# A change to a kernel

A Trainium2 kernel in raw Bass. Each change is traced through the code before it is run; then its result is given, and at the end why.

## The inputs

From the reference program:

~~~python
D_MODEL = 1024
BATCH = 1
SEQ = 256
DEPTH = 2
D_MLSTM = D_MODEL
N_MLSTM_HEADS = 4
MLSTM_HEAD_DIM = D_MLSTM // N_MLSTM_HEADS
D_CONV = D_MODEL
N_CONV_GROUPS = 8
D_MIX = D_MLSTM + D_CONV
D_IN_PROJ = 2 * D_MLSTM + 2 * D_CONV
MLSTM_CONV_K = 4
CONFORMER_CONV_K = 31
CHUNK = 128
D_FF = 4 * D_MODEL
N_ADA = 6
EPS = 1e-6
DEPTH_2 = 1
MEM_LEN = 256
RMS_EPS = 1e-6
NEG_INF = -1e30
FORCE = 1e6
POOL_WINDOWS = (2, 4, 8, 16)
POOL_GROUPS = len(POOL_WINDOWS)
POOL_GROUP_DIM = D_MODEL // 8
POOL_WIDTH = POOL_GROUPS * POOL_GROUP_DIM
NSA_HEADS = 16
NSA_KV_HEADS = 4
NSA_GROUP = NSA_HEADS // NSA_KV_HEADS
HEAD_DIM = 64
NSA_WIDTH = NSA_HEADS * HEAD_DIM
KV_WIDTH = NSA_KV_HEADS * HEAD_DIM
CMP_LEN = 32
CMP_STRIDE = 16
SEL_BLOCK = 64
N_SELECT = 16
WINDOW = 512
NSA_Q_BLOCK = 64
X_HEADS = 4
X_HEAD_DIM = 128
X_WIDTH = X_HEADS * X_HEAD_DIM
N_BUCKETS = 32
MAX_DISTANCE = 128
PEER_HEADS = 8
N_KEYS = 128
N_EXPERTS = N_KEYS * N_KEYS
PEER_QDIM = 256
PEER_HALF = PEER_QDIM // 2
def setup_inputs(seed=0):
    out = dict(first_inputs(seed))
    for name, value in second_inputs(seed + 1).items():
        if name != "x":
            out[name + "_2"] = value
    return out
def setup_inputs(seed=0):
    import zlib
    import numpy as np
    out = dict(_drawn_inputs(seed))
    spreads = {}
    factors = {'b_conv_m': 5.224,
     'g_mh': 3.716,
     'b_dw': 3.966,
     'g_cn': 2.967,
     'b_cn': 8.0,
     'pe_k_2': 64.0,
     'g_mem_2': 8.0,
     'g_ffn_2': 5.874,
     'rel_bias_2': 3.061,
     'pool_scale_2': 3.895}
    for name, (base, spread) in spreads.items():
        noise = np.random.default_rng([zlib.crc32(name.encode()), seed]).standard_normal(out[name].shape)
        drawn = base * np.exp(spread * noise) if base else spread * noise
        out[name] = __import__('jax').numpy.asarray(drawn.astype(out[name].dtype))
    for name, factor in factors.items():
        out[name] = (out[name] * factor).astype(out[name].dtype)
    return out
~~~

## The kernel

This version passes the check below. Parts that the changes do not touch are left out, as marked.

~~~python
from contextlib import ExitStack
import concourse.bass as bass
import numpy as np
from concourse import mybir
ALU = mybir.AluOpType
ACT = mybir.ActivationFunctionType
AX = mybir.AxisListType
F32 = mybir.dt.float32
U32 = mybir.dt.uint32
P = 128
T = 256
D = 1024
CT = D // P
DEPTH = 2
# ... lines 15 to 28 left out
B_CONV_M, G_MH, B_DW, G_CN, B_CN = 80, 88, 96, 104, 112
W_DW, W_CONV = 120, 368
NPC = 400
NH, G, R, HD = 16, 4, 4, 64
N_BUCKETS = 32
CMP_LEN, CMP_STRIDE = 32, 16
NCMP = (T - CMP_LEN) // CMP_STRIDE + 1
# ... lines 36 to 52 left out
def weight_jobs():
    jobs = []
# ... lines 55 to 68 stand in the diff
    jobs += [(f"x_out{j}", 2, 0) for j in range(2)]
    jobs += [(f"w_o{j}", 2, 0) for j in range(4)]
    jobs += [(f"peer_q{j}", 2, 0) for j in range(1, PH)]
    return jobs
# ... lines 73 to 148 left out
def build_program(nc, a, out):
    ctx = ExitStack()
    with ctx:
        def sb(name, shape, dt=F32):
            return ctx.enter_context(nc.sbuf_tensor(name, shape, dt))
        ring = sb("ring", [P, RING, SLOT])
        xT = sb("xT", [P, CT, T])
        hT = sb("hT", [P, CT, T])
# ... lines 157 to 163 left out
        U = cut(8192).rearrange("p (c t) -> p c t", t=T)
# ... lines 165 to 171 left out
        def piece(lo, n):
            return region[:, lo:lo + n]
# ... lines 174 to 179 left out
        q2T = piece(12288, 2048).rearrange("p (c t) -> p c t", t=T)
        cmpT = piece(14336, 1024).rearrange("p (m c t) -> p m c t", m=2, t=T)
        oxT = piece(14336, 1024).rearrange("p (c t) -> p c t", t=T)
        kselT = piece(15360, 1024).rearrange("p (m c t) -> p m c t", m=2, t=T)
# ... lines 184 to 196 stand in the diff
        blk = tmp[:, :, :].rearrange("p c t -> p (c t)")[:, 0:1920].rearrange("p (m g c i) -> p m g c i", m=2, g=2, i=CMP_LEN)
        win = [tmp[:, 0:4, :], tmp[:, 4:8, :]]
        qpT = piece(0, 4096).rearrange("p (c t) -> p c t", t=T)
        subT = piece(30720, 2048).rearrange("p (c t) -> p c t", t=P)
# ... lines 201 to 225 left out
        ident = sb("ident", [P, P])
        ones = sb("ones", [P, P])
        eps_col = sb("eps_col", [P, 1])
# ... lines 229 to 250 left out
        wgn = small_piece(0, 384).rearrange("p (k n) -> p k n", k=CT)
        bgate = small_piece(448, 96).rearrange("p (s n) -> p s n", s=2)
        has = sb("has", [P, 1])
        cmpc = small_piece(384, 60).rearrange("p (m g c) -> p m g c", m=2, g=2)
        cmp_rows = small_piece(3072, 256, 2 * NCMP)
        vc = small_piece(544, 256, NCMP).rearrange("p (g e) -> p g e", g=2)
# ... lines 257 to 263 stand in the diff
        top_i = small_piece(256, 64).bitcast(U32).rearrange("p (c k) -> p c k", k=TOPK)
# ... lines 265 to 277 left out
        pj = [ctx.enter_context(nc.psum_tensor(f"pj{i}", [P, 2, T], F32)) for i in range(2)]
        st = ctx.enter_context(nc.psum_tensor("st", [P, CT, T], F32))
        ms = [ctx.enter_context(nc.psum_tensor(f"ms{i}", [P, 2, T], F32)) for i in range(2)]
        sems = {}
        def sem(name):
            if name not in sems:
                sems[name] = ctx.enter_context(nc.semaphore(name))
            return sems[name]
        ring_full = [sem(f"ring_full{i}") for i in range(RING)]
        jobs = weight_jobs()
        job_at = {j: n for n, j in enumerate(jobs)}
        full_at = []
# ... lines 290 to 301 stand in the diff
                    MERGE_BANKS += [banks % 2, (banks + 1) % 2]
                    banks += 2
                elif name[:7] == "nsa_out":
                    MERGE_BANKS.append(banks % 2)
# ... lines 306 to 314 left out
        def _(sp):
# ... lines 316 to 330 left out
            for n, (name, l, j) in enumerate(jobs):
                if n >= RING:
                    sp.wait_ge(sem("slot_used"), n - RING + 1)
# ... lines 334 to 336 left out
            sp.wait_ge(sem("slot_used"), len(jobs))
# ... lines 338 to 378 left out
            pool.dma_start(wgn[:, :, :], a["wgn"]).then_inc(sem("wgn_in"), 16)
# ... lines 380 to 388 left out
            pool.wait_ge(sem("memT_ready"), 1)
# ... lines 390 to 413 left out
        def _(pe):
            bank = 0
            emptied = {"proj_drained": 0, "merge_drained": 0}
            emptied_at = []
            def take_bank(by="proj_drained", other=False):
                nonlocal bank
                if bank >= 2 and not other:
                    pe.wait_ge(sem(emptied_at[bank - 2][0]), emptied_at[bank - 2][1])
                emptied[by] += 1
                emptied_at.append((by, emptied[by]))
                bank += 1
                return pj[(bank - 1) % 2]
            def ring_slot(job):
                n = job_at[job]
                pe.wait_ge(ring_full[n % RING], full_at[n])
                return ring[:, n % RING, :]
# ... lines 430 to 435 left out
            def spread_x():
                nonlocal spreads
# ... lines 438 to 452 stand in the diff
                    pe.wait_ge(sem("x_squared"), c + 1)
# ... lines 454 to 456 left out
            def wide_tile(job, m, b):
                w = ring_slot(job).rearrange("p (k n) -> p k n", n=256)
                for k in range(CT):
                    i = nc.tensor.matmul(b[:, m, :], w[:, k, P * m:P * m + P], hT[:, k, :], start=(k == 0), stop=(k == CT - 1))
                if m == 1:
                    i.then_inc(sem("slot_used"), 1)
            def wide(name, l, js, first_wait=None):
                if first_wait is not None:
                    banks = [take_bank(), take_bank()]
                    ws = [ring_slot((name, l, j)).rearrange("p (k n) -> p k n", n=256) for j in js[:2]]
                    for k in range(CT):
                        pe.wait_ge(sem("h_ready"), first_wait + k + 1)
                        for w, b in zip(ws, banks):
                            for m in range(2):
                                i = nc.tensor.matmul(b[:, m, :], w[:, k, P * m:P * m + P], hT[:, k, :], start=(k == 0 and m == 0), stop=(k == CT - 1 and m == 1))
                            if k == CT - 1:
                                i.then_inc(sem("slot_used"), 1)
                    js = js[2:]
                for j in js:
                    b = take_bank()
                    for m in range(2):
                        wide_tile((name, l, j), m, b)
            for l in range(DEPTH):
                wide("w_in", l, W_IN_ORDER[:10], 16 * l)
                pe.wait_ge(sem("wqkv_in"), 16 * (l + 1))
                pe.wait_ge(sem("proj_drained"), bank)
# ... lines 483 to 499 left out
                for s in range(2):
                    for hp in range(2):
                        b = take_bank()
                        for h in range(2):
                            for d in range(2):
                                c = 2 * (2 * hp + h) + d
                                i = nc.tensor.matmul(b[:, h, :], U[:, c, P * s:P * s + P], wqkv[:, 2, c, :],
# ... lines 507 to 512 stand in the diff
                pe.wait_ge(sem("wvg_kept"), l + 1)
                n = 0
                for m, src in enumerate((U, qT, kT)):
# ... lines 516 to 519 left out
                            i = nc.tensor.matmul(ms[0][0:2 * H, 0, :], w, src[:, c, :], start=(n == 0), stop=(n == 23))
                            n += 1
# ... lines 522 to 528 stand in the diff
                i.then_inc(sem("r_turned"), 1)
                for h in range(H):
# ... lines 531 to 562 left out
                for c in range(CT):
                    if c % 2 == 0:
# ... lines 565 to 574 stand in the diff
                        if j == 0 and half:
# ... lines 576 to 579 left out
                    if half:
                        i.then_inc(sem("slot_used"), 1)
# ... lines 582 to 602 left out
                for j in range(8):
                    if j < len(begun):
                        b = begun[j]
                    else:
# ... lines 607 to 623 stand in the diff
                    if j % 2 == 0:
                        b = take_bank()
                    for k in range(16):
# ... lines 627 to 633 stand in the diff
                w = second_slot(name).rearrange("p (k n) -> p k n", k=k_tiles)
                b = take_bank(by)
                for n, m in enumerate(tiles):
                    for k in range(k_tiles):
                        i = nc.tensor.matmul(b[:, n, :], w[:, k, P * m:P * m + P], src[:, k, :], start=(k == 0), stop=(k == k_tiles - 1))
                if last:
                    i.then_inc(sem("slot_used"), 1)
                else:
                    i.then_inc(sem("half_slot"), 1)
            def tokens(name, src):
                w = second_slot(name).rearrange("p (k n) -> p k n", k=CT)
                b = take_bank()
                for n in range(2):
                    for k in range(CT):
                        i = nc.tensor.matmul(b[:, n, :], src[:, k, P * n:P * n + P], w[:, k, :], start=(k == 0), stop=(k == CT - 1))
                i.then_inc(sem("slot_used"), 1)
            firsts = [(second_slot(name).rearrange("p (k n) -> p k n", k=CT), take_bank()) for name in ("kcmp", "vcmp")]
            for k in range(CT):
                pe.wait_ge(sem("h_ready"), 4 * CT + k + 1)
                for w, b in firsts:
                    for m in range(2):
                        i = nc.tensor.matmul(b[:, m, :], w[:, k, P * m:P * m + P], hT[:, k, :], start=(k == 0 and m == 0), stop=(k == CT - 1 and m == 1))
                    if k == CT - 1:
                        i.then_inc(sem("slot_used"), 1)
            for j in range(4):
                w = second_slot(f"q{j}").rearrange("p (k r n) -> p k r n", k=CT, r=2)
                b = take_bank()
                for r in range(2):
                    for k in range(CT):
                        i = nc.tensor.matmul(b[:, r, :], w[:, k, r, :], hT[:, k, :], start=(k == 0), stop=(k == CT - 1))
                i.then_inc(sem("slot_used"), 1)
            columns("ksel", hT)
# ... lines 666 to 677 stand in the diff
                for i_ in range(CMP_LEN):
                    i = nc.tensor.matmul(ms[1][0:2 * NCMP, 0, P * m:P * m + P], blk[:, m, :, :, i_], wcmp[m][:, i_, :],
                                         start=(i_ == 0), stop=(i_ == CMP_LEN - 1))
            i.then_inc(sem("cmp_made"), 1)
            columns("qx0", hT)
            pe.wait_ge(sem("cmp_kept"), 1)
# ... lines 684 to 698 stand in the diff
                    pe.wait_ge(sem("scores_kept"), u)
                if g == "x":
                    for h in range(XH):
                        i = nc.tensor.matmul(st[:, h, :], qxT[:, h, P * s:P * s + P], kxT[:, h, :], start=True, stop=True)
                    i.then_inc(sem("scores2_made"), 1)
                    return
                gp, lo, n = g // 2, HD * (g % 2), P * (s + 1)
                for m in range(2):
                    for r in range(R):
                        nc.tensor.matmul(st[:, R * m + r, 0:n], q2T[lo:lo + HD, R * gp + r, P * s:P * s + P], kselT[lo:lo + HD, m, gp, 0:n],
                                         start=True, stop=True)
                for r in range(R):
# ... lines 711 to 716 stand in the diff
                pe.wait_ge(sem("probs_ready"), u + 1)
                for m in range(1 if g == "x" else 2):
# ... lines 719 to 729 left out
            def values(u):
# ... lines 731 to 742 left out
                for hf in range(2):
                    o = b[HD * hf:HD * hf + HD, 0, :].rearrange("p (a t) -> p a t", a=2)
                    for m in range(2):
                        for j in range(s + 1):
                            nc.tensor.matmul(o, v2[:, m, j, HD * g:HD * g + HD], probsT[:, m, j, hf:R:2, :], start=(m == 0 and j == 0), stop=False)
# ... lines 748 to 756 stand in the diff
                    pe.wait_ge(sem("pooled"), 1)
                    for m in range(2):
                        b = take_bank()
# ... lines 760 to 762 left out
                elif name[:8] == "pool_out":
                    pe.wait_ge(sem("mix_kept"), 1)
                    columns(name, poolT, by="merge_drained", k_tiles=4, last=False)
                    columns(name, poolT, by="merge_drained", k_tiles=4, tiles=(2, 3))
                elif name[:7] == "nsa_out":
                    pe.wait_ge(sem("o_kept"), 2 * G)
                    columns(name, oT, by="merge_drained")
# ... lines 770 to 780 left out
            for j in range(2):
                columns(f"x_out{j}", oxT, by="merge_drained", k_tiles=4, last=False)
                columns(f"x_out{j}", oxT, by="merge_drained", k_tiles=4, tiles=(2, 3))
# ... lines 784 to 798 left out
                            i.then_inc(sem("slot_used"), 1)
                        else:
                            pe.wait_ge(sem("acc_made"), 2)
                            pe.sem_inc(sem("slot_used"), 1)
# ... lines 803 to 838 left out
                i.then_inc(sem("slot_used"), 1)
# ... lines 840 to 872 left out
        def _(act):
            steps = 0
            def link(i):
                nonlocal steps
                steps += 1
                i.then_inc(sem("act_step"), 1)
                act.wait_ge(sem("act_step"), steps)
            norms = 0
            bank = 0
# ... lines 882 to 888 left out
            def norm_pair(n):
                act.wait_ge(sem("sums_kept"), n + 1)
                nc.scalar.activation(y_inv, y_sum, ACT.Sqrt, bias=eps_col[:, 0:1], scale=1.0 / D).then_inc(sem("y_std"), 1)
                act.wait_ge(sem("y_inv_ready"), n + 1)
                for s in range(2):
                    i = nc.scalar.activation(y_diag[:, P * s:P * s + P], ident[:, :], ACT.Copy, scale=y_inv[:, s:s + 1])
                i.then_inc(sem("y_diag_ready"), 1)
                std_x()
# ... lines 897 to 899 left out
            for c in range(CT):
                nc.scalar.activation(tmp[:, c, :], xT[:, c, :], ACT.Square).then_inc(sem("x_squared"), 1)
# ... lines 902 to 904 left out
            def drain(dst, func, n=2, job=None, other=None):
                nonlocal bank, qkv
                if job:
                    act.wait_ge(sem("slot_used"), job_at[job] + 1)
                else:
                    qkv += 1
                    act.wait_ge(sem("qkv_made"), qkv)
                i = nc.scalar.activation(dst, (other or pj[bank % 2])[:, 0:n, :], func)
                i.then_inc(sem("proj_drained"), 1)
                bank += 1
                return i
            h_tiles = 0
            def finish_h(l, shift):
                nonlocal h_tiles
                for c in range(CT):
                    h_tiles += 1
                    act.wait_ge(sem("h_scaled"), h_tiles)
                    nc.scalar.activation(hT[:, c, :], hT[:, c, :], ACT.Identity, bias=modc[:, l, shift + c:shift + c + 1]).then_inc(sem("h_ready"), 1)
            def drain_y(l, which, c, job, other=None):
                nonlocal bank
                n = 2 * l + which - 2
                act.wait_ge(sem("slot_used"), job_at[job] + 1)
                src = (other or pj[bank % 2])[:, 0, :]
                nc.scalar.activation(y[:, c, :], src, ACT.Copy, scale=mod_scale[:, l, which, c:c + 1]).then_inc(sem("y_kept"), 1)
                if c > 1:
                    act.wait_ge(sem("y_summed"), CT * n + c)
                nc.scalar.activation(y_sq if c else y_acc, src, ACT.Square).then_inc(sem("proj_drained"), 1)
# ... lines 932 to 942 stand in the diff
                for s in range(2):
                    for hp in range(2):
                        drain(vtok[:, s, 512 * hp:512 * hp + 512].rearrange("p (a t) -> p a t", a=2), ACT.Copy)
                drain_u(l, W_IN_ORDER[10:12])
                for h in range(H):
                    act.wait_ge(sem("conv_m_ready"), H * l + h + 1)
                    nc.scalar.activation(xc[:, 2 * h:2 * h + 2, :], xc[:, 2 * h:2 * h + 2, :], ACT.Silu).then_inc(sem("xc_ready"), 1)
                    if h:
                        drain(qT[:, 2 * h - 2:2 * h, :], ACT.Copy)
                drain(qT[:, 6:8, :], ACT.Copy)
                for h in range(H):
                    drain(kT[:, 2 * h:2 * h + 2, :], ACT.Copy)
                act.wait_ge(sem("gates_made"), l + 1)
                nc.scalar.activation(gates[:, :], ms[0][0:2 * H, 0, :], ACT.Identity, bias=bg[:, 0:1]).then_inc(sem("gates_kept"), 1)
                act.wait_ge(sem("qkv_made"), 12 * (l + 1))
                act.wait_ge(sem("fg_moved"), l + 1)
                link(nc.scalar.activation(fgr[:, 0, :], ms[0][0:H, 1, :], ACT.Copy))
# ... lines 960 to 968 stand in the diff
                    hn = l * H + h
# ... lines 970 to 972 left out
                    nc.scalar.copy(en_b[:, :], ms[0][:, 1, :]).then_inc(sem("en_kept"), 1)
# ... lines 974 to 976 left out
                    if h < 3:
                        drain_u(l, [5 + h])
                for h in range(H):
                    act.wait_ge(sem("hm_centred"), H * l + h + 1)
# ... lines 981 to 986 stand in the diff
                act.wait_ge(sem("var_made"), 2 * l + 2)
                nc.scalar.activation(vrow, ms[0][0:CT, 0, :], ACT.Sqrt, bias=eps_col[0:CT, 0:1], scale=1.0 / P).then_inc(sem("var_std"), 1)
                for c in range(CT):
                    if c % 2 == 0:
                        act.wait_ge(sem("gn_scaled"), 4 * l + c // 2 + 1)
                    nc.scalar.activation(U[:, 16 + c, :], U[:, 16 + c, :], ACT.Silu, bias=pc[:, l, B_CN + c:B_CN + c + 1],
                                         scale=pc[:, l, G_CN + c:G_CN + c + 1]).then_inc(sem("mix_ready"), 1)
                for c in range(CT):
                    if c == 0:
                        act.wait_ge(sem("mod_kept"), 2 if l == 0 else 5)
# ... lines 997 to 1021 stand in the diff
            def drain2(dst, name, func=ACT.Copy, shape=None):
                nonlocal bank
                act.wait_ge(sem("slot_used"), job_at[(name, 2, 0)] + 1)
                src = pj[bank_of()][:, :, :]
                if shape:
                    src = src.rearrange("p a t -> p (a t)")
                bank += 1
                return nc.scalar.activation(dst, src, func).then_inc(sem("proj_drained"), 1)
            merged_banks = 0
            def bank_of():
                return (bank + merged_banks) % 2
            drain2(cmpT[:, 0], "kcmp")
            drain2(cmpT[:, 1], "vcmp")
            act.wait_ge(sem("proj_drained"), bank)
            act.sem_inc(sem("cmpT_kept"), 1)
            for j in range(4):
                drain2(q2T[:, 2 * j:2 * j + 2, :], f"q{j}")
            act.wait_ge(sem("bias_out"), 16)
            drain2(kselT[:, 0], "ksel")
# ... lines 1041 to 1064 stand in the diff
                if name[:2] == "gm":
                    j = int(name[2:])
                    drain2(gm[:, 2 * j:2 * j + 2, :], name, ACT.Sigmoid)
                elif name == "mix":
                    for m in range(2):
# ... lines 1070 to 1073 left out
                        i.then_inc(sem("proj_drained"), 1)
                        bank += 1
                    act.wait_ge(sem("proj_drained"), bank)
                    act.sem_inc(sem("mix_kept"), 1)
# ... lines 1078 to 1081 left out
                else:
                    j = int(name[4:])
                    drain2(poolT[:, 2 * j:2 * j + 2, :], name)
                    if j == 1:
                        act.wait_ge(sem("proj_drained"), bank)
                        act.sem_inc(sem("pool_kept"), 1)
# ... lines 1088 to 1110 left out
                        nc.scalar.copy(probsT[:, m, j].rearrange("p r t -> p (r t)"), pj[bank_of()][:, :, :].rearrange("p a t -> p (a t)")).then_inc(sem("proj_drained"), 1)
# ... lines 1112 to 1115 left out
                    nc.scalar.copy(pcmpT[0:nb, :, :].rearrange("p r t -> p (r t)"), pj[bank_of()][0:nb, :, :].rearrange("p a t -> p (a t)")).then_inc(sem("proj_drained"), 1)
                    bank += 1
                act.wait_ge(sem("proj_drained"), bank)
# ... lines 1119 to 1129 left out
                i.then_inc(sem("proj_drained"), 1)
                bank += 1
                act.wait_ge(sem("proj_drained"), bank)
# ... lines 1133 to 1139 left out
                act.wait_ge(sem("slot_used"), job_at[(f"peer_q{j}", 2, 0)] + 1)
                nc.scalar.copy(qpT[:, 2 * j:2 * j + 2, :], pj[bank_of()][:, :, :]).then_inc(sem("qp_kept"), 1)
                act.wait_ge(sem("qp_kept"), j + 2)
                act.sem_inc(sem("proj_drained"), 1)
# ... lines 1144 to 1155 left out
                    act.sem_inc(sem("proj_drained"), 1)
# ... lines 1157 to 1162 left out
                act.sem_inc(sem("proj_drained"), 1)
# ... lines 1164 to 1198 left out
        def _(dve):
# ... lines 1200 to 1206 left out
            def link(i):
                dve.wait_ge(sem("dve_step"), count(i))
# ... lines 1209 to 1234 left out
            def sum_pair(n, between=None):
                for c in range(CT):
                    dve.wait_ge(sem("y_kept"), CT * n + c + 1)
                    if c:
                        dve.wait_ge(sem("y_summed"), CT * n + c)
                    i = nc.vector.tensor_tensor(xy if c else xy_acc, xT[:, c, :], y[:, c, :], ALU.mult)
                    if 0 < c < CT - 1:
                        made = count(i)
                        dve.wait_ge(sem("y_squared"), CT * n + c + 1)
                        nc.vector.tensor_tensor(y_acc, y_acc, y_sq, ALU.add)
                        nc.vector.tensor_tensor(yg_acc, yg_acc, yg_sq, ALU.add)
                        dve.wait_ge(sem("dve_step"), made)
                        i = nc.vector.tensor_tensor(xy_acc, xy_acc, xy, ALU.add)
                    i.then_inc(sem("y_summed"), 1)
                    if between:
                        between(c)
            def norm_pair(n, then):
                dve.wait_ge(sem("sums_made"), n + 1)
                link(nc.vector.tensor_copy(sums[:, 2:8], ms[0][:, 0, 0:6]))
                link_to(nc.vector.tensor_tensor(sums[:, 2:8], sums[:, 2:8], ms[0][:, 0, 6:12], ALU.add), "sums_kept", n + 1)
                dve.wait_ge(sem("y_std"), n + 1)
                link_to(nc.vector.reciprocal(y_inv, y_inv), "y_inv_ready", n + 1)
                link(nc.vector.tensor_tensor(t_sum, yg_sum, y_inv, ALU.mult))
                link(nc.vector.scalar_tensor_tensor(t_sum, xy_sum, 2.0, t_sum, ALU.mult, ALU.add))
                link(nc.vector.tensor_tensor(t_sum, t_sum, y_inv, ALU.mult))
                link(nc.vector.tensor_tensor(x_sum, x_sum, t_sum, ALU.add))
                invert_x()
                dve.wait_ge(sem("y_spread"), n + 1)
                def scale_y(c):
                    return count(nc.vector.tensor_tensor(y[:, c, :], y[:, c, :], ms[0][:, 0, :], ALU.mult))
                scaled = [scale_y(0)]
                for c in range(CT):
                    dve.wait_ge(sem("dve_step"), scaled[c])
                    nc.vector.tensor_tensor(xT[:, c, :], xT[:, c, :], y[:, c, :], ALU.add).then_inc(sem("x_ready"), 1)
                    if c + 1 < CT:
                        scaled.append(scale_y(c + 1))
                    dve.wait_ge(sem("x_ready"), CT * n + c + 1)
                    then(c)
# ... lines 1273 to 1285 left out
            def long_conv(l, pair):
                a, b = U[:, 16 + 2 * pair:18 + 2 * pair, :], U[:, 24 + 2 * pair:26 + 2 * pair, :]
                dve.wait_ge(sem("proj_drained"), 60 * l + (2 * pair + 2 if pair < 3 else 16))
# ... lines 1289 to 1291 left out
            def short_conv(l):
                dve.wait_ge(sem("proj_drained"), 60 * l + 10)
# ... lines 1294 to 1301 left out
            def ada_chunks(count_):
                first = (ada_at - ADA_FIRST) // 2
                for n in range(first, first + count_):
# ... lines 1305 to 1310 stand in the diff
                for n in kinds:
# ... lines 1312 to 1314 left out
                dve.sem_inc(sem("mod_kept"), 1)
# ... lines 1316 to 1328 left out
            for l in range(DEPTH):
# ... lines 1330 to 1348 left out
                for h in range(H):
# ... lines 1350 to 1364 left out
                    nc.vector.tensor_tensor(tmp[:, 2 * h:2 * h + 2, :], st[:, 6:8, :], den[:, :].unsqueeze(1).broadcast_to([P, 2, T]), ALU.mult).then_inc(sem("head_done"), 1)
# ... lines 1366 to 1371 left out
                nc.vector.reciprocal(vrow, vrow).then_inc(sem("var_inverse"), 1)
# ... lines 1373 to 1390 left out
                nc.vector.reciprocal(vrow, vrow).then_inc(sem("var_inverse"), 1)
                for b in range(4):
                    dve.wait_ge(sem("gn_spread"), 4 * l + b + 1)
                    nc.vector.tensor_tensor(U[:, 16 + 2 * b:18 + 2 * b, :], U[:, 16 + 2 * b:18 + 2 * b, :], st[:, 2 * b:2 * b + 2, :], ALU.mult).then_inc(sem("gn_scaled"), 1)
# ... lines 1395 to 1400 left out
                if l == 0:
                    ada_chunks(4)
                    modulation(0, 40, 48, (3,))
# ... lines 1404 to 1417 stand in the diff
                for g in range(2):
                    for hf in range(2):
                        src = cmpT[:, m, g, 16 * hf:16 * hf + 16 * NCMP].rearrange("p (c i) -> p c i", i=16)
# ... lines 1421 to 1423 left out
            dve.wait_ge(sem("proj_drained"), GATE_BANK)
# ... lines 1425 to 1427 left out
            def merge(job, tiles, branch, how):
# ... lines 1429 to 1433 left out
                dst = merged[:, tiles:tiles + 2, :]
# ... lines 1435 to 1438 left out
                nc.vector.tensor_tensor(dst, dst, g, ALU.add).then_inc(sem("merge_drained"), 1)
            def scaled_scores(u):
# ... lines 1441 to 1444 left out
                if u == 1:
                    dve.wait_ge(sem("vx_kept"), 1)
                if g == "x":
                    link(nc.vector.tensor_scalar(pb[:, 0], st[:, 0:R, :], float(P) ** -0.5, None, ALU.mult))
                    dve.sem_inc(sem("scores_kept"), 1)
# ... lines 1450 to 1482 left out
            def pool_windows():
                dve.wait_ge(sem("pool_kept"), 1)
                dve.wait_ge(sem("cmp_made"), 1)
                dve.wait_ge(sem("rcount_in"), 16)
                src = poolT
                for k in range(4):
                    sh, dst = 1 << k, win[k % 2]
# ... lines 1490 to 1615 left out
~~~

## The check

Each version is built for the chip and then run in the instruction-level simulator with its race detector on. The run must end, and the outputs must be finite and agree with the reference within bounds. A version can fail by a data race, a semaphore race, a deadlock, NaN or inf, wrong values, a read of memory that it has not written, or a refusal by the build. The simulator fills memory that was never written with NaN and refuses most reads of bytes that still belong to an earlier tile. The race detector takes semaphore waits and drains, with what follows from them, as order. Queue order serves between TensorE's matmuls and transposes, except in the row-tile case below; on another engine it does not order a compute instruction's write after an earlier compute instruction's read, whatever the distance. It also counts as data races, when nothing orders them, two engines on one PSUM bank and 32-partition quadrant, reads included; two matmuls from different row tiles of one tiling mode into one bank and quadrant; and two Pool instructions in which different Q7 cores both read or both write the same 16 partitions, the cores being counted from each operand's start partition. A wait on an engine's compute instruction covers its earlier compute instructions. Most reads of SBUF or PSUM bytes last written under another tensor's name are refused, padding included.

## Change 1, to the kernel above

~~~diff
--- before.py
+++ after.py
@@ -55,14 +55,21 @@
     for l in range(DEPTH):
         for j in W_IN_ORDER:
             jobs.append(("w_in", l, j))
+            if l and j == 4:
+                jobs.append(("memk1", 2, 0))
+        if l:
+            jobs.append(("memv0", 2, 0))
         for j in range(8):
             jobs.append(("w_out", l, j))
+        if l:
+            jobs.append(("memv1", 2, 0))
         for j in range(16):
             jobs.append(("w_ff1", l, j))
         for j in range(16):
             jobs.append(("w_ff2", l, j))
-    for j in ("kcmp", "vcmp", "q0", "q1", "q2", "q3", "ksel", "vsel", "kwin", "vwin", "qx0", "qx1",
-              "memk0", "memk1", "memv0", "memv1"):
+        if l == 0:
+            jobs.append(("memk0", 2, 0))
+    for j in ("kcmp", "vcmp", "q0", "q1", "q2", "q3", "ksel", "vsel", "kwin", "vwin", "qx0", "qx1"):
         jobs.append((j, 2, 0))
     for names in FILL:
         jobs += [(j, 2, 0) for j in names if j != "mix"]
@@ -184,13 +191,13 @@
         onehot = piece(16384, 512)
         bias_w = piece(16896, 512)
         rel = piece(17408, NH)
-        wqkv_free = piece(18432, 1024)
+        mem_square = piece(26624, 1024)
         v2 = piece(16384, 1024).rearrange("p (m s e) -> p m s e", m=2, s=2)
-        kxT = piece(17408, 1024).rearrange("p (c t) -> p c t", t=T)
-        vx = piece(18432, 1024).rearrange("p (s e) -> p s e", s=2)
+        kxT = piece(22528, 1024).rearrange("p (c t) -> p c t", t=T)
+        vx = piece(23552, 1024).rearrange("p (s e) -> p s e", s=2)
         probs = [piece(19456, 2048).rearrange("p (m r t) -> p m r t", m=2, r=R),
                  piece(24576, 2048).rearrange("p (m r t) -> p m r t", m=2, r=R)]
-        probsT = piece(21504, 2048).rearrange("p (m j r t) -> p m j r t", m=2, j=2, r=R)
+        probsT = piece(17408, 2048).rearrange("p (m j r t) -> p m j r t", m=2, j=2, r=R)
         memtok = piece(22528, 2048).rearrange("p (s d) -> p s d", s=2)
         memT = piece(24576, 2048).rearrange("p (c t) -> p c t", t=T)
         bias = [piece(26624, 2048).rearrange("p (h t) -> p h t", h=NH), piece(28672, 4096).rearrange("p (h t) -> p h t", h=NH)]
@@ -257,7 +264,7 @@
         pcmp = small_piece(800, 120).rearrange("p (b r c) -> p b r c", b=2, r=R)
         pcmpT = small_piece(920, 512, NCMP).rearrange("p (r t) -> p r t", r=R)
         stat = small_piece(1432, 72).rearrange("p (b n m r) -> p b n m r", b=2, n=3, m=3)
-        rc = piece(19456 + 2048 + 2048 + 0, 1024).rearrange("p (g t) -> p g t", g=4)
+        rc = piece(21504, 1024).rearrange("p (g t) -> p g t", g=4)
         mstat = sb("mstat", [P, 2, 2])
         warm = sb("warm", [P, 1])
         top_v = small_piece(0, 64).rearrange("p (c k) -> p c k", k=TOPK)
@@ -290,12 +297,12 @@
         for n, j in enumerate(jobs):
             before = full_at[n - RING] if n >= RING else 0
             full_at.append(before + 16)
-        MERGE_BANKS, GATE_BANK, banks = [], None, 60 * DEPTH
+        MERGE_BANKS, GATE_BANK, banks = [], None, 60 * DEPTH + 2
         for j in jobs[job_at[("kcmp", 2, 0)]:job_at[("vwin", 2, 0)] + 1]:
             banks += 1
+        banks += 2
+        GATE_BANK = banks
         banks += 1
-        GATE_BANK = banks
-        banks += 6
         for (g, s), names in zip(UNITS, FILL):
             for k, name in enumerate(names):
                 if name[:8] == "pool_out":
@@ -438,15 +445,30 @@
                 spreads += 1
                 pe.wait_ge(sem("x_diag_ready"), spreads)
                 nc.tensor.matmul(ms[1][:, 0, :], ones[:, :], x_diag, start=True, stop=True).then_inc(sem("x_spread"), 1)
-            def norm_pair(n):
+            def norm_pair(n, mem=None):
                 pe.wait_ge(sem("y_summed"), CT * n + CT - 1)
                 column_sums((y_acc, xy_acc, yg_acc), 0)
                 pe.wait_ge(sem("y_summed"), CT * n + CT)
                 pe.wait_ge(sem("y_squared"), CT * n + CT)
                 column_sums((y_sq, xy, yg_sq), 6).then_inc(sem("sums_made"), 1)
+                if mem:
+                    mem_half(mem, 0, st[:, 0:2, :])
                 pe.wait_ge(sem("y_diag_ready"), n + 1)
                 nc.tensor.matmul(ms[0][:, 0, :], ones[:, :], y_diag, start=True, stop=True).then_inc(sem("y_spread"), 1)
                 spread_x()
+                if mem:
+                    mem_half(mem, 1, st[:, 0:2, :])
+            def mem_half(name, n, b):
+                w = ring_slot((name, 2, 0)).rearrange("p (k n) -> p k n", k=CT)
+                if n == 0 and name == "memk0":
+                    pe.wait_ge(sem("memT_ready"), 1)
+                for k in range(CT):
+                    if name[:4] == "memk":
+                        i = nc.tensor.matmul(b[:, n, :], w[:, k, P * n:P * n + P], memT[:, k, :], start=(k == 0), stop=(k == CT - 1))
+                    else:
+                        i = nc.tensor.matmul(b[:, n, :], memT[:, k, P * n:P * n + P], w[:, k, :], start=(k == 0), stop=(k == CT - 1))
+                if n:
+                    i.then_inc(sem("slot_used"), 1)
             pe.wait_ge(sem("consts"), 1)
             for s in range(2):
                 for c in range(CT):
@@ -507,6 +529,9 @@
                                                      start=(d == 0), stop=(d == 1))
                         i.then_inc(sem("qkv_made"), 1)
                 wide("w_in", l, W_IN_ORDER[10:12])
+                if l:
+                    take_bank(other=True)
+                    wide_tile(("w_in", l, 4), 0, st[:, 0:2, :])
                 heads_of(0, xc, "xc_ready")
                 heads_of(1, xc)
                 pe.wait_ge(sem("proj_drained"), bank)
@@ -522,7 +547,13 @@
                 i.then_inc(sem("gates_made"), 1)
                 pe.wait_ge(sem("gates_kept"), l + 1)
                 nc.tensor.matmul(ms[0][0:H, 1, :], ident[0:2 * H, H:2 * H], gates[:, :], start=True, stop=True).then_inc(sem("fg_moved"), 1)
-                wide("w_in", l, [4])
+                if l:
+                    wide_tile(("w_in", l, 4), 1, st[:, 0:2, :])
+                    b = take_bank()
+                    for n in range(2):
+                        mem_half("memk1", n, b)
+                else:
+                    wide("w_in", l, [4])
                 pe.wait_ge(sem("rows_ready"), l + 1)
                 for s in range(2):
                     i = nc.tensor.transpose(ms[0][:, 0, H * s:H * s + H], lrow[:, 2, P * s:P * s + P], ident[0:H, 0:H])
@@ -565,10 +596,15 @@
                         pe.wait_ge(sem("hm_squared"), H * l + c // 2 + 1)
                     i = nc.tensor.matmul(ms[0][0:CT, 0, :], to_row[:, c // 2, :], hT[:, c, :], start=(c == 0), stop=(c == CT - 1))
                 i.then_inc(sem("var_made"), 1)
+                if l:
+                    b = take_bank()
+                    mem_half("memv0", 0, b)
                 pe.wait_ge(sem("var_inverse"), 2 * l + 1)
                 for h in range(H):
                     i = nc.tensor.matmul(st[:, h, :], pick[:, h, :], vrow, start=True, stop=True)
                 i.then_inc(sem("hm_spread"), 1)
+                if l:
+                    mem_half("memv0", 1, b)
                 def out_half(j, b, half):
                     w = ring_slot(("w_out", l, j)).rearrange("p (k n) -> p k n", n=P)
                     for k in range(8 * half, 8 * half + 8):
@@ -607,17 +643,18 @@
                         b = take_bank()
                         out_half(j, b, 0)
                     out_half(j, b, 1)
-                norm_pair(2 * l)
+                norm_pair(2 * l, "memv1" if l else None)
                 wide("w_ff1", l, list(range(16)), 16 * l + 8)
                 pe.wait_ge(sem("proj_drained"), bank)
                 for j in range(16):
                     w = ring_slot(("w_ff2", l, j)).rearrange("p (k n) -> p k n", n=P)
-                    if l == DEPTH - 1 and j == 4:
+                    if l == 0 and j == 12:
                         pe.wait_ge(sem("mem_scaled"), 1)
                         for c in range(CT):
                             for s in range(2):
                                 i = nc.tensor.transpose(st[:, c, P * s:P * s + P], memtok[:, s, P * c:P * c + P], ident[:, :])
                         i.then_inc(sem("mem_turned"), 1)
+                    if l == DEPTH - 1 and j == 4:
                         pe.wait_ge(sem("bias_in"), 32)
                         nc.tensor.matmul(ms[1][0:NH, :, :].rearrange("p a t -> p (a t)"), rel[0:N_BUCKETS, :], onehot[0:N_BUCKETS, :],
                                          start=True, stop=True).then_inc(sem("bias_made"), 1)
@@ -627,7 +664,7 @@
                         kk = 16 * (j % 2) + k
                         i = nc.tensor.matmul(b[:, 0, :], w[:, k, :], U[:, kk, :], start=(kk == 0), stop=(kk == 31))
                     i.then_inc(sem("slot_used"), 1)
-                norm_pair(2 * l + 1)
+                norm_pair(2 * l + 1, "memk0" if l == 0 else None)
             def second_slot(name):
                 return ring_slot((name, 2, 0))
             def columns(name, src, by="proj_drained", k_tiles=CT, tiles=(0, 1), last=True):
@@ -666,12 +703,6 @@
             tokens("vsel", hT)
             columns("kwin", hT)
             tokens("vwin", hT)
-            pe.wait_ge(sem("wgn_in"), 16)
-            b = take_bank()
-            for s in range(2):
-                for k in range(CT):
-                    i = nc.tensor.matmul(b[:, 0, 48 * s:48 * s + 48], hT[:, k, P * s:P * s + P], wgn[:, k, :], start=(k == 0), stop=(k == CT - 1))
-            i.then_inc(sem("bgate_made"), 1)
             pe.wait_ge(sem("wcmp_in"), 32)
             pe.wait_ge(sem("blk_ready"), 1)
             for m in range(2):
@@ -684,15 +715,12 @@
             for m in range(2):
                 i = nc.tensor.transpose(ms[1][:, 0, 32 * m:32 * m + 2 * NCMP], cmp_rows[:, P * m:P * m + P], ident[0:2 * NCMP, 0:2 * NCMP])
             i.then_inc(sem("cmp_made"), 1)
-            columns("qx1", hT)
-            pe.wait_ge(sem("cmp_kept"), 2)
-            for g in range(2):
-                i = nc.tensor.transpose(ms[1][0:NCMP, 1, P * g:P * g + P], cmpc[:, 1, g, :], ident[:, :])
-            i.then_inc(sem("cmp_made"), 1)
-            pe.wait_ge(sem("memT_ready"), 1)
-            columns("memk0", memT)
-            columns("memk1", memT)
-            tokens("memv0", memT)
+            pe.wait_ge(sem("wgn_in"), 16)
+            b = take_bank()
+            for s in range(2):
+                for k in range(CT):
+                    i = nc.tensor.matmul(b[:, 0, 48 * s:48 * s + 48], hT[:, k, P * s:P * s + P], wgn[:, k, :], start=(k == 0), stop=(k == CT - 1))
+            i.then_inc(sem("bgate_made"), 1)
             def scores(u):
                 g, s = UNITS[u]
                 if u:
@@ -711,6 +739,14 @@
                     i = nc.tensor.matmul(ms[0][:, 0, 16 * r:16 * r + NCMP], q2T[lo:lo + HD, R * gp + r, P * s:P * s + P],
                                          cmpc[lo:lo + HD, 0, gp, :], start=True, stop=True)
                 i.then_inc(sem("scores2_made"), 1)
+            pe.wait_ge(sem("cmp_kept"), 2)
+            pe.wait_ge(sem("vx_kept"), 1)
+            scores(0)
+            columns("qx1", hT)
+            pe.wait_ge(sem("cmp_kept"), 2)
+            for g in range(2):
+                i = nc.tensor.transpose(ms[1][0:NCMP, 1, P * g:P * g + P], cmpc[:, 1, g, :], ident[:, :])
+            i.then_inc(sem("cmp_made"), 1)
             def turn(u):
                 g, s = UNITS[u]
                 pb = probs[u % 2]
@@ -748,9 +784,6 @@
                     i = nc.tensor.matmul(o, vc[0:nb, gp, lo:lo + HD], pcmpT[0:nb, hf:R:2, :], start=False, stop=True)
                 i.then_inc(sem("o_made"), 1)
             pe.wait_ge(sem("cmp_kept"), 3)
-            scores(0)
-            tokens("memv1", memT)
-            pe.wait_ge(sem("vx_kept"), 1)
             def fill(name):
                 if name == "mix":
                     pe.wait_ge(sem("wpg_in"), 16)
@@ -932,11 +965,16 @@
                 bank += 1
                 act.wait_ge(sem("y_kept"), CT * n + c + 1)
                 nc.scalar.activation(yg_sq if c else yg_acc, y[:, c, :], ACT.Square).then_inc(sem("y_squared"), 1)
-            def drain_u(l, js):
+            def drain_u(l, js, other=None):
                 for j in js:
-                    drain(U[:, 2 * j:2 * j + 2, :], ACT.Sigmoid if j >= 12 or 4 <= j < 8 else ACT.Copy, job=("w_in", l, j))
+                    drain(U[:, 2 * j:2 * j + 2, :], ACT.Sigmoid if j >= 12 or 4 <= j < 8 else ACT.Copy, job=("w_in", l, j), other=other)
+            def keep_mem(dst, name):
+                act.wait_ge(sem("slot_used"), job_at[(name, 2, 0)] + 1)
+                return nc.scalar.copy(dst, st[:, 0:2, :])
             for l in range(DEPTH):
                 finish_h(l, 0)
+                if l:
+                    keep_mem(kxT[:, 0:2, :], "memk0")
                 drain_u(l, W_IN_ORDER[:10])
                 act.wait_ge(sem("wvg_made"), l + 1)
                 nc.scalar.copy(wvg, ms[0][:, 0, 0:64]).then_inc(sem("wvg_kept"), 1)
@@ -960,9 +998,11 @@
                 link(nc.scalar.activation(fgr[:, 1, :], fgr[:, 0, :], ACT.Abs))
                 link(nc.scalar.activation(fgr[:, 1, :], fgr[:, 1, :], ACT.Exp, scale=-1.0))
                 nc.scalar.activation(fgr[:, 2, :], fgr[:, 1, :], ACT.Ln, bias=ones[0:H, 0:1]).then_inc(sem("softplus"), 1)
-                drain_u(l, [4])
+                drain_u(l, [4], st[:, 0:2, :] if l else None)
                 act.wait_ge(sem("m_ready"), l + 1)
                 nc.scalar.activation(rows[:, 1, :], lrow[:, 1, :], ACT.Exp, scale=-1.0).then_inc(sem("rows_ready"), 1)
+                if l:
+                    drain(kxT[:, 2:4, :], ACT.Copy, job=("memk1", 2, 0))
                 act.wait_ge(sem("r_turned"), l + 1)
                 nc.scalar.copy(rcol[:, :, :].rearrange("p s h -> p (s h)"), ms[0][:, 0, 0:2 * H]).then_inc(sem("rcol_kept"), 1)
                 for h in range(H):
@@ -981,6 +1021,8 @@
                     nc.scalar.activation(hT[:, 2 * h:2 * h + 2, :], tmp[:, 2 * h:2 * h + 2, :], ACT.Square).then_inc(sem("hm_squared"), 1)
                 act.wait_ge(sem("var_made"), 2 * l + 1)
                 nc.scalar.activation(vrow, ms[0][0:CT, 0, :], ACT.Sqrt, bias=eps_col[0:CT, 0:1], scale=1.0 / DH).then_inc(sem("var_std"), 1)
+                if l:
+                    drain(vx[:, :, 0:256], ACT.Copy, job=("memv0", 2, 0))
                 for b in range(4):
                     act.wait_ge(sem("gn_centred"), 4 * l + b + 1)
                     nc.scalar.activation(tmp[:, 2 * b:2 * b + 2, :], U[:, 16 + 2 * b:18 + 2 * b, :], ACT.Square).then_inc(sem("gn_squared"), 1)
@@ -997,25 +1039,28 @@
                     drain_y(l, 2, c, ("w_out", l, c), ms[1] if c == 2 else None)
                 norm_pair(2 * l)
                 finish_h(l, 24)
+                if l:
+                    keep_mem(vx[:, :, 256:512], "memv1").then_inc(sem("vx_kept"), 1)
                 for j in range(16):
                     link_dst = U[:, 2 * j:2 * j + 2, :]
                     act.wait_ge(sem("slot_used"), job_at[("w_ff1", l, j)] + 1)
                     link(nc.scalar.activation(link_dst, pj[bank % 2][:, :, :], ACT.Relu))
                     nc.scalar.activation(link_dst, link_dst, ACT.Square).then_inc(sem("proj_drained"), 1)
                     bank += 1
-                if l == DEPTH - 1:
-                    act.wait_ge(sem("mem_in"), 16)
-                    for t in range(2):
-                        link(nc.scalar.activation(wqkv_free[:, :], memtok[:, t, :], ACT.Square, accum_out=mstat[:, 0, t:t + 1]))
-                    nc.scalar.activation(mstat[:, 1, :], mstat[:, 0, :], ACT.Sqrt, bias=eps_col[:, 0:1], scale=1.0 / D).then_inc(sem("mem_std"), 1)
                 act.wait_ge(sem("mod_kept"), 4 if l == 0 else 5)
                 for c in range(CT):
                     drain_y(l, 3, c, ("w_ff2", l, 2 * c + 1))
-                    if l == DEPTH - 1 and c == 1:
+                    if l == 0 and c == 3:
+                        act.wait_ge(sem("mem_in"), 16)
+                        for t in range(2):
+                            link(nc.scalar.activation(mem_square, memtok[:, t, :], ACT.Square, accum_out=mstat[:, 0, t:t + 1]))
+                        nc.scalar.activation(mstat[:, 1, :], mstat[:, 0, :], ACT.Sqrt, bias=eps_col[:, 0:1], scale=1.0 / D).then_inc(sem("mem_std"), 1)
+                    if l == 0 and c == 5:
                         act.wait_ge(sem("mem_turned"), 1)
                         for m in range(CT):
                             i = nc.scalar.activation(memT[:, m, :], st[:, m, :], ACT.Copy, scale=pc2[:, G_MEM2 + m:G_MEM2 + m + 1])
                         i.then_inc(sem("memT_ready"), 1)
+                    if l == DEPTH - 1 and c == 1:
                         act.wait_ge(sem("bias_made"), 1)
                         nc.scalar.copy(bias_w[0:NH, 0:T], ms[1][0:NH, 0, :]).then_inc(sem("bias_copied"), 1)
                 norm_pair(2 * l + 1)
@@ -1041,24 +1086,18 @@
             drain2(v2[:, 0], "vsel")
             drain2(kselT[:, 1], "kwin")
             drain2(v2[:, 1], "vwin")
-            act.wait_ge(sem("bgate_made"), 1)
-            nc.scalar.activation(bgate[:, :, :].rearrange("p s n -> p (s n)"), pj[bank_of()][:, 0, 0:96], ACT.Sigmoid).then_inc(sem("proj_drained"), 1)
-            bank += 1
             act.wait_ge(sem("cmp_made"), 1)
             nc.scalar.copy(cmp_rows, ms[1][0:2 * NCMP, 0, :]).then_inc(sem("cmp_kept"), 1)
             drain2(qxT[:, 0:2, :], "qx0")
             act.wait_ge(sem("cmp_made"), 2)
             nc.scalar.copy(cmpc[:, 0].rearrange("p g c -> p (g c)"), ms[1][:, 0, 0:2 * NCMP])
             nc.scalar.copy(cmpc[:, 1].rearrange("p g c -> p (g c)"), ms[1][:, 0, 32:32 + 2 * NCMP]).then_inc(sem("cmp_kept"), 1)
+            act.wait_ge(sem("bgate_made"), 1)
+            nc.scalar.activation(bgate[:, :, :].rearrange("p s n -> p (s n)"), pj[bank_of()][:, 0, 0:96], ACT.Sigmoid).then_inc(sem("proj_drained"), 1)
+            bank += 1
             drain2(qxT[:, 2:4, :], "qx1")
             act.wait_ge(sem("cmp_made"), 3)
             nc.scalar.copy(vc[:, :, :].rearrange("p g e -> p (g e)"), ms[1][0:NCMP, 1, :]).then_inc(sem("cmp_kept"), 1)
-            drain2(kxT[:, 0:2, :], "memk0")
-            drain2(kxT[:, 2:4, :], "memk1")
-            drain2(vx[:, :, 0:256], "memv0")
-            drain2(vx[:, :, 256:512], "memv1")
-            act.wait_ge(sem("proj_drained"), bank)
-            act.sem_inc(sem("vx_kept"), 1)
             turned = 0
             def keep_fill(name):
                 nonlocal bank, merged_banks
@@ -1305,6 +1344,12 @@
                     dve.wait_ge(sem(f"ada_full{n % ADA_BUFS}"), 16 * (n // ADA_BUFS + 1))
                     for m in range(2):
                         ada_tile(ada_in[:, n % ADA_BUFS, m, :])
+            def scale_mem():
+                dve.wait_ge(sem("mem_std"), 1)
+                link(nc.vector.reciprocal(mstat[:, 1, :], mstat[:, 1, :]))
+                for t in range(2):
+                    i = nc.vector.tensor_scalar(memtok[:, t, :], memtok[:, t, :], mstat[:, 1, t:t + 1], None, ALU.mult)
+                i.then_inc(sem("mem_scaled"), 1)
             def modulation(l, first, last_col, kinds):
                 dve.wait_ge(sem("ada_used"), ADA_TILES * l + last_col)
                 link(nc.vector.tensor_tensor(modc[:, l, first:last_col], mod_sum[:, ADA_TILES * l + first:ADA_TILES * l + last_col], pc[:, l, B_ADA + first:B_ADA + last_col], ALU.add))
@@ -1404,14 +1449,9 @@
                     ada_chunks(ADA_TILES // 2)
                     modulation(1, 0, 48, (0, 1, 2, 3))
                 if l == DEPTH - 1:
-                    dve.wait_ge(sem("mem_std"), 1)
-                    link(nc.vector.reciprocal(mstat[:, 1, :], mstat[:, 1, :]))
-                    for t in range(2):
-                        i = nc.vector.tensor_scalar(memtok[:, t, :], memtok[:, t, :], mstat[:, 1, t:t + 1], None, ALU.mult)
-                    i.then_inc(sem("mem_scaled"), 1)
                     dve.wait_ge(sem("bias_in"), 32)
                     nc.vector.memset(bias_w[0:NH, T:512], NEG).then_inc(sem("bias_masked"), 1)
-                sum_pair(2 * l + 1)
+                sum_pair(2 * l + 1, (lambda c: scale_mem() if c == 4 else None) if l == 0 else None)
                 norm_pair(2 * l + 1, (lambda c: pre_norm(l + 1, 0, c)) if l + 1 < DEPTH else gain_norm_mix)
             dve.wait_ge(sem("cmpT_kept"), 1)
             for m in range(2):
~~~

### Trace

1. The hunks in order.
- Job list: memk0 moves after layer 0's w_ff2, memk1 after layer 1's w_in 4, memv0 before w_out, memv1 after w_out.
- Region pieces: `mem_square` at 26624, kxT at 22528, vx at 23552, probsT at 17408, rc at 21504.
- Bank constants: base `60 * DEPTH + 2`, then +2, GATE_BANK, +1.
- PE `norm_pair` gains memory halves into `st[:, 0:2, :]`, and `mem_half` is new.
- PE layer 1: `take_bank(other=True)` and half of w_in 4 into st before the heads; its second half and memk1 after the gates; memv0 around the variance; memv1 in `norm_pair`, and memk0 in layer 0's `norm_pair`.
- The memory transposes move to layer 0, j == 12.
- The PE tail is reordered: bgate later, `scores(0)` earlier.
- ACT: `drain_u(other)`, `keep_mem`, new drains, moved square and memT copies, tail reordered.
- DVE: `scale_mem` runs inside layer 0's `sum_pair`.

2. Job order against `slot_used`. PE finishes w_in 4 with `wide_tile(..., 1, ...)`, whose m == 1 increments, then memk1 (its increment is at n == 1). This matches the list. memv0 follows the last w_in and precedes the completion of w_out 0. memv1 comes in `norm_pair(2)`, before w_ff1, and memk0 after layer 0's last w_ff2. Each `job_at + 1` threshold thus belongs to its own job. Closed for the printed jobs.

3. Can layer 0's memory preparation stall? After `drain_y` for c = 3, ACT squares memtok and increments `mem_std`. DVE calls `scale_mem` after c = 4, which needs `y_kept` for c = 4, from w_ff2 9. PE waits on `mem_scaled` only at j = 12, after w_ff2 11. ACT then waits on `mem_turned` after c = 5, whose job, w_ff2 11, is already issued. No cycle appears. The issue point of memtok's DMA is in left-out lines.

4. Is st free for memk0 and the first half of w_in 4? `mem_half("memk0", 0, ...)` waits on `memT_ready`, which ACT's last st copy increments. ACT's `keep_mem(kxT[:, 0:2, :], "memk0")` stands before `drain_u(l, W_IN_ORDER[:10])`, and PE reaches w_in 4 only after `pe.wait_ge(sem("proj_drained"), bank)`, met by those later drains. A wait on an engine's compute instruction covers its earlier compute instructions, so that read is ordered.

5. Bank counts, first for layer 0. PE takes 10 for `W_IN_ORDER[:10]`, 4 for the values, and 2 for `W_IN_ORDER[10:12]`, which makes 16; `long_conv` agrees with its `16`. ACT then drains four q pairs and four k pairs, which gives 24, and w_in 4 gives 25. Three more w_in, 8 w_out, 16 w_ff1 and 8 pairs of w_ff2 give 60. This agrees with `60 * DEPTH`, and the two memory drains through pj (memk1, memv0) explain the `+ 2`. `keep_mem` increments no `proj_drained`.

6. Layer 1, PE side. Before the change w_in 4 took its bank after the gates, where ACT drains it. Now the code after `wide("w_in", l, W_IN_ORDER[10:12])` is `take_bank(other=True)`. There bank goes from 76 to 77 and `emptied_at[76]` becomes 77. The heads follow. The body of `heads_of` is left out, but ACT drains eight head pairs with the default `pj[bank % 2]`, and the total of 60 needs eight banks, so it is read as taking eight. Bank then stands at 85.

7. Does the parity still agree? The first head pair on PE is index 77, so pj[1]. ACT's counter is 76 when it reaches `drain(qT[:, 2 * h - 2:2 * h, :], ACT.Copy)`, so it reads pj[0]. The two sides disagree by one through all eight pairs, because ACT counts w_in 4 only at `drain_u(l, [4], ...)`, after the heads. The q and k values would be mixed up. The question is whether the run gets far enough for this to reach an output.

8. Do the heads themselves stall on the shifted waits? Index 78 waits on `emptied_at[76]`, which is `proj_drained` 77; ACT's first q drain supplies it, as `qkv_made` rises with that pair. Index 79 waits on 78, supplied by the second. Index 84 waits on `emptied_at[82]`, which is 83, supplied by ACT's seventh head drain. ACT's eighth waits only for the eighth `qkv_made`. So all eight are issued and drained, and `proj_drained` reaches 60 + 24 = 84.

9. The next PE line is `pe.wait_ge(sem("proj_drained"), bank)` with bank 85. Who raises the count to 85? After `drain(kT[:, 2 * h:2 * h + 2, :], ACT.Copy)` for h = 3, ACT executes `act.wait_ge(sem("gates_made"), l + 1)`, which needs 2. The only printed increment is PE's `i.then_inc(sem("gates_made"), 1)`, which comes after the blocked wait. ACT's 85th drain is `drain_u(l, [4], st[:, 0:2, :] if l else None)`, behind that gates wait. It also waits on `slot_used` for w_in 4, which the m == 1 half increments, and that half is issued after the gates too.

10. Could something else supply the missing count? The printed `proj_drained` increments are all ACT's, in `drain`, `drain_y`, w_ff1 and the tail; the rest come later in ACT's queue. DVE increments `merge_drained` for merges, all in the tail. If layer 0 left a surplus, `pe.wait_ge(sem("proj_drained"), bank)` would be loose in the passing code, but step 5 gives exactly 60. In layer 0 the branch `if l:` is not taken, so its wait is for 24 and is met. The cycle belongs to layer 1 alone: PE waits for ACT's w_in 4 drain, and ACT waits for PE's gates.

11. Remaining places, briefly. kxT at 22528 and vx at 23552 cover memtok's 22528 to 24575, which is dead once `mem_turned` fires. memT ends at 26624, where `mem_square` starts, so those do not overlap. probsT ends at 19456, where `probs[0]` begins. What layer 1 keeps in these region bytes is in left-out lines. `scores(0)` writes st after waits on `cmp_kept` 2 and `vx_kept`.

12. Weighing. The parity fault of step 7 would give wrong values, but the kernel cannot reach its outputs. The cycle of step 9 is met on every schedule, since it rests on counts and queue order, not on timing. The one assumption is that the unseen `heads_of` takes its eight banks as the total requires. An earlier race in the region bytes cannot be shown from the printed lines. The forecast is a deadlock in layer 1, with PE at `proj_drained` 85 and ACT at `gates_made` 2.

Verdict before the run: it deadlocks (chance of passing: 5 in 100).

### Result

The version deadlocked.

~~~text
DeadlockException: Deadlock detected!
simulate(): machine quiescent with 12 timeline(s) still parked — deadlock:
  Core 0: ACT waits for PE, PE waits for ACT.
  Core 0: ACT is stuck at I-7285 (Activation, kernel.py:994): gates_made (Sem171) is 1 and must be >= 2. PE I-3305 (Matmult, kernel.py:545) would add 1, but comes 24 instructions after I-3281, where PE is stuck.
  Core 0: PE is stuck at I-3281 (EventSemaphore, just before kernel.py:545): proj_drained (Sem166) is 84 and must be >= 85. ACT I-7296 (Activation, kernel.py:945) would add 1, but comes 9 instructions after I-7285, where ACT is stuck; 125 more instructions would add to it.
  Core 0: DVE is stuck at I-10582 (TensorScalarPtr, kernel.py:1387): softplus (Sem230) is 1 and must be >= 2. ACT I-7294 (Activation, kernel.py:1000) would add 1, but comes 7 instructions after I-7285, where ACT is stuck.
  Core 0: S
~~~

## Trying a fix

Step 9 found it: the message's `proj_drained` 84 of 85 and `gates_made` 1 of 2 are its cycle, with DVE at `softplus` behind ACT. The repair must book w_in 4 in ACT's order, after the heads, which cures step 7's parity too. The message is cut after DVE.

~~~diff
--- before.py
+++ after.py
@@ -531,5 +531,4 @@
                 wide("w_in", l, W_IN_ORDER[10:12])
                 if l:
-                    take_bank(other=True)
                     wide_tile(("w_in", l, 4), 0, st[:, 0:2, :])
                 heads_of(0, xc, "xc_ready")
@@ -549,4 +548,5 @@
                 nc.tensor.matmul(ms[0][0:H, 1, :], ident[0:2 * H, H:2 * H], gates[:, :], start=True, stop=True).then_inc(sem("fg_moved"), 1)
                 if l:
+                    take_bank(other=True)
                     wide_tile(("w_in", l, 4), 1, st[:, 0:2, :])
                     b = take_bank()
~~~

The wait before the gates now asks for 84, which ACT's eight head drains supply. The heads use indices 76 to 83 on both sides, w_in 4 books 84 and memk1 takes 85 in `pj[1]`, so parity agrees and the total stays 122. `rows_ready` orders the later use of `st` after its drain. The risk is a hidden second fault: left-out DVE counts, or Pool loads behind the now earlier `memT_ready`. Chance of passing: 82 in 100.

The patched version passed the check.

The run confirms that the cycle is gone and that the version passes; the patched version was not run on a chip. The patch cures the fault: the bank is booked where ACT counts its drain. The wait before the gates falls from 85 to 84, which still covers all eight head drains, and `rows_ready` covers the drain of `w_in` 4 out of `st`. It gives up nothing: the first half of `w_in` 4 still precedes the heads. The left-out DVE counts and Pool loads, named as a risk, raised no fault in this run.

## Why change 1 failed

The deciding rule comes from the code: a wait on an engine must not count an increment that only its own later work enables. Before the change, `wide("w_in", l, [4])` took its bank after the gates, so the running `bank` before them held only drains that ACT could already make.

The Trainium skill's page on debugging hangs names an unsatisfiable set of semaphore waits as a cause, so a chip would hang too (not run).

The trace in hindsight. Steps 8 and 9 decided it, and both hold.

Steps 6 and 8 rested on the left-out body of `heads_of`, taken as eight banks; the reported counts bear that out. Step 7's parity fault was real in this version, likely giving wrong q and k values, but the hang hid it, and the patched version lacks it. Steps 3 and 11 left the issue of memtok's DMA and the other users of the region bytes open. The deadlocked run does not settle the other users of the region bytes; the patched version keeps those lines and passed the simulator.

To carry over. When a change books a bank early on the producing engine, recount every later wait on the running `bank` total, and check that the consumer can make that drain before anything that depends on the wait. Compare both engines' bank parity in between.
